# A change to a kernel

A Trainium2 kernel in Tile. Each change is traced through the code before it is run; then its result is given, and at the end why.

## The inputs

From the reference program:

~~~python
D_MODEL = 1024
BATCH = 1
SEQ = 1024
DEPTH = 1
DEC_BATCH = 1
DEC_SEQ = 1024
PAST_LEN = 128
N_META = 16
GRID_W = 64
HEAD_DIM = 64
N_Q_HEADS = 8
N_KV_HEADS = 2
ATTN_WIDTH = N_Q_HEADS * HEAD_DIM
KV_WIDTH = N_KV_HEADS * HEAD_DIM
LRU_WIDTH = D_MODEL - ATTN_WIDTH
LRU_BLOCKS = 8
LRU_BLOCK_W = LRU_WIDTH // LRU_BLOCKS
IN_WIDTH = ATTN_WIDTH + 2 * KV_WIDTH + 2 * LRU_WIDTH
CONV_W = 4
CONV_LEFT = 2
LRU_C = 8.0
ROPE_AXIS_DIM = HEAD_DIM // 2
ROPE_THETA = 10000.0
Q_BLOCK = 128
FFN_HIDDEN = -(-8 * D_MODEL // (3 * 256)) * 256
EPS = 1e-6
kernel_name = "hymba_griffin_axial_gqa_encoder"
_drawn_inputs = setup_inputs
def setup_inputs(seed: int = 0) -> dict:
    key = jax.random.key(seed)
    ks = jax.random.split(key, 24)
    f32 = jnp.float32
    nrm = lambda k, shape, scale: scale * jax.random.normal(k, shape, f32)
    gain = lambda k, shape: 1.0 + 0.02 * jax.random.normal(k, shape, f32)
    u = jax.random.uniform(ks[14], (DEPTH, 2, LRU_WIDTH), f32, minval=0.9, maxval=0.999)
    s = u ** (1.0 / LRU_C)
    lru_lam = jnp.log(s) - jnp.log1p(-s)
    return {
        "x_prompt": jax.random.normal(ks[0], (BATCH, SEQ, D_MODEL), f32),
        "x_sample": jax.random.normal(ks[1], (DEC_BATCH, DEC_SEQ, D_MODEL), f32),
        "meta_tokens": nrm(ks[2], (N_META, D_MODEL), 1.0),
        "norm_mix_g": gain(ks[3], (DEPTH, D_MODEL)),
        "w_in": nrm(ks[4], (DEPTH, D_MODEL, IN_WIDTH), D_MODEL ** -0.5),
        "q_norm_g": gain(ks[5], (DEPTH, HEAD_DIM)),
        "k_norm_g": gain(ks[6], (DEPTH, HEAD_DIM)),
        "conv_w": nrm(ks[7], (DEPTH, CONV_W, LRU_WIDTH), CONV_W ** -0.5),
        "conv_b": nrm(ks[8], (DEPTH, LRU_WIDTH), 0.01),
        "lru_w_a": nrm(ks[9], (DEPTH, 2, LRU_BLOCKS, LRU_BLOCK_W, LRU_BLOCK_W), LRU_BLOCK_W ** -0.5),
        "lru_b_a": nrm(ks[10], (DEPTH, 2, LRU_WIDTH), 0.01),
        "lru_w_x": nrm(ks[11], (DEPTH, 2, LRU_BLOCKS, LRU_BLOCK_W, LRU_BLOCK_W), LRU_BLOCK_W ** -0.5),
        "lru_b_x": nrm(ks[12], (DEPTH, 2, LRU_WIDTH), 0.01),
        "lru_lam": lru_lam,
        "attn_out_g": gain(ks[15], (DEPTH, ATTN_WIDTH)),
        "lru_out_g": gain(ks[16], (DEPTH, LRU_WIDTH)),
        "w_out": nrm(ks[17], (DEPTH, D_MODEL, D_MODEL), D_MODEL ** -0.5),
        "norm_ffn_g": gain(ks[18], (DEPTH, D_MODEL)),
        "w_gate_up": nrm(ks[19], (DEPTH, D_MODEL, 2 * FFN_HIDDEN), D_MODEL ** -0.5),
        "w_down": nrm(ks[20], (DEPTH, FFN_HIDDEN, D_MODEL), FFN_HIDDEN ** -0.5),
        "final_norm_g": gain(ks[21], (D_MODEL,)),
    }
def setup_inputs(seed=0):
    import zlib
    import numpy as np
    out = dict(_drawn_inputs(seed))
    spreads = {}
    factors = {'q_norm_g': 4.66,
     'k_norm_g': 4.675,
     'lru_b_a': 21.95,
     'lru_b_x': 8.0,
     'attn_out_g': 14.993,
     'lru_out_g': 15.025,
     'norm_ffn_g': 5.18,
     'final_norm_g': 7.489}
    for name, (base, spread) in spreads.items():
        noise = np.random.default_rng([zlib.crc32(name.encode()), seed]).standard_normal(out[name].shape)
        drawn = base * np.exp(spread * noise) if base else spread * noise
        out[name] = __import__('jax').numpy.asarray(drawn.astype(out[name].dtype))
    for name, factor in factors.items():
        out[name] = (out[name] * factor).astype(out[name].dtype)
    return out
~~~

## The kernel

This version passes the check below. Parts that the changes do not touch are left out, as marked.

~~~python
from contextlib import ExitStack
import concourse.bass as bass
import concourse.tile as tile
from concourse import mybir
from concourse._compat import with_exitstack
from concourse.masks import make_identity
F32 = mybir.dt.float32
F32R = mybir.dt.float32r
AF = mybir.ActivationFunctionType
ALU = mybir.AluOpType
AX = mybir.AxisListType
PSUM = bass.MemoryType.PSUM
P = 128
D = 1024
KD = D // P
NT = 1024
TT = NT // P
NM = 16
L = NT + NM
HD = 64
NH = 8
NKV = 2
LW = 512
CT = LW // P
HID = 2816
NHT = HID // P
EPS = 1e-6
LRU_C = 8.0
K_AT = 3
TK = 1.1
GELU_A = 0.044715
GELU_S = 0.7978845608028654
NEG = -3.0e38
class Engine:
    COST = {
        "act": lambda op, n, a: 0.06 + n * 0.00087,
        "dve": lambda op, n, a: 0.07 + n * (0.00052 if op in ("tensor_copy", "tensor_scalar", "memset") else 0.00104),
        "pool": lambda op, n, a: 0.10 + n * (0.165 if ALU.pow in a else 0.0012 if op == "tensor_copy" else 0.00225),
        "pe": lambda op, n, a: max(0.107, n * 0.000417),
    }
    def __init__(self, eng, kind, plan):
        self.eng, self.kind, self.plan, self.free = eng, kind, plan, 0.0
    def __getattr__(self, op):
        fn = getattr(self.eng, op)
        if op == "dma_start":
            return fn
        def emit(*args, **kw):
            r = fn(*args, **kw)
            out = kw.get("out", args[0] if args else None)
            n = 1
            for d in out.shape[1:]:
                n *= d
            cost = self.COST[self.kind](op, n, args)
            plan = self.plan
            if self.kind == "pe":
                plan.now += cost
            else:
                other = plan.dep if plan.by is not self else 0.0
                self.free = max(self.free, plan.now, other) + cost
                plan.dep, plan.by = self.free + 0.1, self
                plan.end = max(plan.end, plan.dep)
            return r
        return emit
class Plan:
    def __init__(self):
        self.now = self.dep = self.end = 0.0
        self.by = None
        self.tasks = []
    def spawn(self, g, wait=0.0):
        self.tasks.append([self.now + wait, g])
        return g
    def tick(self, us=0.0):
        self.now += us
        for e in list(self.tasks):
            if e[0] <= self.now + 1e-6:
                self.dep = self.end = 0.0
                self.by = None
                try:
                    wait = next(e[1])
                    e[0] = max(self.now + 0.2, self.end) if wait is None else self.now + wait
                except StopIteration:
                    self.tasks.remove(e)
        self.dep = self.end = 0.0
    def live(self, *gs):
        return any(e[1] is g for e in self.tasks for g in gs)
    def wait_for(self, cond):
        while not cond():
            self.now = max(self.now, min(e[0] for e in self.tasks))
            self.tick()
    def finish(self, *gs):
        self.wait_for(lambda: not self.live(*gs))
    def drain(self):
        while self.tasks:
            self.finish(*[e[1] for e in self.tasks])
@with_exitstack
def hymba_kernel(ctx, tc, ins, outs, dbg=None):
# ... lines 97 to 101 left out
    spawn, tick, live, wait_for, finish, drain = (
        plan.spawn, plan.tick, plan.live, plan.wait_for, plan.finish, plan.drain)
    sb = ctx.enter_context(tc.tile_pool(name="sb", bufs=1))
    ctx.enter_context(tc.manual_schedule())
    def slot(tag, shape, dt=F32, name=None):
        return sb.tile(shape, dt, tag=tag, name=name or tag)
    def fv(ap):
        return ap.bitcast(F32)
    def dump(name, ap):
        if dbg is not None and name in dbg:
            sync.dma_start(out=dbg[name], in_=ap)
    idf = sb.tile([P, P], F32, name="idf")
    make_identity(nc, idf)
    ones2 = sb.tile([P, 2], F32, name="ones2")
    dve.memset(ones2, 1.0)
    onec = ones2[:, 0:1]
    negh = sb.tile([P, TT], F32, name="negh")
    dve.memset(negh, -0.5)
    sm = ctx.enter_context(tc.tile_pool(name="sm", bufs=4))
    ropeC = {n: sb.tile([P, TT, HD], F32, name="ropeC" + n) for n in "qk"}
    ropeS = {n: sb.tile([P, TT, HD], F32, name="ropeS" + n) for n in "qk"}
    gk_b = sb.tile([P, HD], F32, name="gk_b")
    meta_lru = sb.tile([P, CT, NM], F32, name="meta_lru")
    convw = sb.tile([P, CT, 4], F32, name="convw")
    convb = sb.tile([P, CT], F32, name="convb")
    hb_a = sb.tile([P, 2, CT], F32, name="hb_a")
    hb_x = sb.tile([P, 2, CT], F32, name="hb_x")
    c2 = sb.tile([P, 2, CT], F32, name="c2")
    c2n = sb.tile([P, 2, CT], F32, name="c2n")
    c2d = sb.tile([P, 2, CT], F32, name="c2d")
    g_att = sb.tile([P, CT], F32, name="g_att")
    g_lru = sb.tile([P, CT], F32, name="g_lru")
    kmeta = sb.tile([NM, P], F32, name="kmeta")
    vmeta = sb.tile([NM, NKV, P], F32R, name="vmeta")
    def bcast_rows(ap, n=P):
        return ap[None, :].to_broadcast([n, ap.shape[0]])
# ... lines 138 to 162 left out
    def setup_lru():
# ... lines 164 to 176 left out
        dve.tensor_scalar(hb_x, hb_x, 0.5, None, ALU.mult)
        w = lambda i: arena[:, 264 + 8 * i:272 + 8 * i].rearrange("p (d c) -> p d c", d=2)
        ab, e, t, t2, acc, mx = (w(i) for i in range(6))
        dve.scalar_tensor_tensor(ab, lam, -1.0, lam, ALU.mult, ALU.max)
# ... lines 181 to 196 left out
    def rstd(src_ss, n, width, cols=1):
        ms = sm.tile([P, cols], F32, tag=f"ms{cols}", name="ms")
        pool.tensor_scalar(ms[:n], src_ss, 1.0 / width, EPS, ALU.mult, ALU.add)
        r = sm.tile([P, cols], F32, tag=f"rs{cols}", name="rs")
        pool.tensor_tensor(r[:n], ms[:n], negh[:n, :cols], ALU.pow)
        return r
    class WStream:
        def __init__(self, items, lo_eng):
            self.items = items
            self.n_load = 0
            self.n_split = 0
            self.raw = {}
            self.out = {}
            self.lo_eng = lo_eng
        def load(self):
            i = self.n_load
            if i >= len(self.items):
                return
            self.n_load += 1
            raw = slot(f"wr{i % 2}", [P, 4, 256], name="wraw")
            for dst, src in self.items[i]:
                sync.dma_start(out=raw[:, :, dst], in_=src)
            self.raw[i] = raw
        def split(self):
            i = self.n_split
            if i >= len(self.items):
                return
            self.n_split += 1
            raw = self.raw.pop(i)
            hi = slot(f"wh{i % 2}", [P, 4, 256], F32R, name="whi")
            lo = slot(f"wl{i % 2}", [P, 4, 256], F32R, name="wlo")
            act.copy(hi, raw)
            self.lo_eng(i).tensor_tensor(lo, raw, fv(hi), ALU.subtract)
            self.out[i] = (hi, lo)
        def prime(self, n_split=1):
            self.load()
            self.load()
            for _ in range(n_split):
                self.split()
        def take(self, i, ahead=True):
            if ahead:
                while self.n_split < min(i + 2, len(self.items)):
                    self.split()
                    self.load()
            return self.out.pop(i)
    def wcols(w, kh, c0, n):
        return w[kh * 512:(kh + 1) * 512, c0:c0 + n].rearrange("(k p) c -> p k c", p=P)
    def mm3(out, lh, ll, rh, rl, first, last):
        pe.matmul(out, lhsT=lh, rhs=rh, start=first, stop=False)
        pe.matmul(out, lhsT=lh, rhs=rl, start=False, stop=False)
        pe.matmul(out, lhsT=ll, rhs=rh, start=False, stop=last)
    def chain(*gs):
        for g in gs:
            yield from g
    S_Q = [f"s{i}" for i in range(4)]
    S_Z = [f"s{i}" for i in range(4, 8)]
    S_K, S_C, S_CH, S_CL, S_XIN, S_GW, S_GR = (f"s{i}" for i in range(10, 17))
# ... lines 254 to 256 left out
    def norm_task(src, dst, g_b, n):
        ss = sm.tile([P, 1], F32, tag="ss", name="ss")
        act.activation(dst[:n], src[:n], AF.Square, accum_out=ss[:n])
        r = rstd(ss[:n], n, D)
        yield 1.5
        dve.scalar_tensor_tensor(dst[:n], src[:n], r[:n], g_b[:n], ALU.mult, ALU.mult)
    def trans_half(mk, xn, xs, c0, n, hf):
        tp = mk([P, 4, P], "tp")
        for i in range(4):
            k = hf * 4 + i
            pe.transpose(tp[:, i, :n], xn[:n, k * P:(k + 1) * P], idf[:n, :n])
        hi, lo = xs[hf][:, :, c0:c0 + n], xs[2 + hf][:, :, c0:c0 + n]
        act.copy(hi, tp[:, :, :n])
        dve.tensor_tensor(lo, tp[:, :, :n], fv(hi), ALU.subtract)
    class Trunk:
        pass
    def p1_begin(T, b):
        T.x = ins["x"][b]
# ... lines 275 to 281 left out
        for c0 in (512, 256):
            for kh in range(2):
                items.append([(slice(0, 256), wcols(w_in, kh, c0, 256))])
        T.ws = WStream(items, lambda i: pool if 2 <= i < 10 else dve)
        T.xs = [slot(t, [P, 4, L], F32R, name="xs" + t) for t in X4]
        T.g = sm.tile([P, D], F32, tag="rope", name="gmix", bufs=1)
        T.xt = {}
        T.xn = {}
        T.xt_tags = [S_CH, S_CL] + ([S_K] if b == 0 else [])
        T.xn_tags = [S_XIN, S_GW] + (["V"] if b == 0 else [])
        T.nbuf = len(T.xt_tags)
    def xload(T, t):
        T.xt[t] = slot(T.xt_tags[t % T.nbuf], [P, D], name="xt")
        sync.dma_start(out=T.xt[t], in_=T.x[t * P:(t + 1) * P, :])
    def xnorm(T, t):
        T.xn[t] = slot(T.xn_tags[t % T.nbuf], [P, D], name="xn")
        yield from norm_task(T.xt.pop(t), T.xn[t], T.g, P)
        if t + T.nbuf < TT:
            xload(T, t + T.nbuf)
    def xprep(T, mk, gap):
        nx = spawn(xnorm(T, 0))
        for t in range(TT):
            while live(nx):
                yield
            if t + 1 < TT:
                nx = spawn(xnorm(T, t + 1))
            for hf in range(2):
                trans_half(mk, T.xn[t], T.xs, NM + t * P, P, hf)
                yield gap
            T.ready = t + 1
    def p1(T, b):
        T.st = ExitStack()
        ps = T.ps = T.st.enter_context(tc.tile_pool(name="ps", bufs=1, space=PSUM))
        st = ExitStack()
        ps_a = st.enter_context(tc.tile_pool(name="ps_a", bufs=1, space=PSUM))
        T.tset, T.ti = (0, 1, 2), 0
        def bank(tag, shape, name):
            return (ps_a if tag[0] == "a" else ps).tile(shape, F32, tag=tag, name=name)
        def bank_t(shape, name):
            T.ti += 1
            return bank(f"t{T.tset[T.ti % len(T.tset)]}", shape, name)
        T.bank, T.bank_t = bank, bank_t
        ws, xs = T.ws, T.xs
        def xk(k):
            return xs[k // 4][:, k % 4], xs[2 + k // 4][:, k % 4]
        qtok = [slot(S_Q[i], [P, 2, 512], name=f"qtok{i}") for i in range(4)]
        def norm_rope(ps, dst, C, S, nt, H, tags, prev, done):
            n = nt * H * HD
            act.activation(dst, ps, AF.Square)
            ss = sm.tile([P, nt * H], F32, tag=f"ssh{nt * H}", name="ssh")
            dve.tensor_reduce(ss.rearrange("p (t h) -> p t h", t=nt), dst.rearrange("p t (h d) -> p t h d", d=HD),
                              AX.X, ALU.add)
            r = rstd(ss, P, HD, nt * H)
            yield 2.0 + 0.17 * nt * H
            while live(*prev):
                yield
            tmp = slot(tags, [P, D], name="ropet")
            xnn, sq = tmp[:, 0:n], tmp[:, 512:512 + n]
            for t in range(nt):
                dve.tensor_tensor(
                    xnn[:, t * H * HD:(t + 1) * H * HD].rearrange("p (h d) -> p h d", d=HD),
                    ps[:, t, :].rearrange("p (h d) -> p h d", d=HD),
                    r[:, t * H:(t + 1) * H][:, :, None].to_broadcast([P, H, HD]), ALU.mult)
            done.append(1)
            def swapped(eng, bb):
                for t in range(nt):
                    sl = slice(t * H * HD, (t + 1) * H * HD)
                    xv = xnn[:, sl].rearrange("p (h a b c) -> p h a b c", a=2, b=2, c=16)
                    sv = sq[:, sl].rearrange("p (h a b c) -> p h a b c", a=2, b=2, c=16)
                    Sv = S[:, t].rearrange("p (a b c) -> p a b c", a=2, b=2)
                    eng.tensor_tensor(
                        sv[:, :, :, bb, :], xv[:, :, :, 1 - bb, :],
                        Sv[:, :, bb, :][:, None].to_broadcast([P, H, 2, 16]), ALU.mult)
            swapped(dve, 1)
            yield 0.4 * nt
            pool.tensor_tensor(
                dst.rearrange("p t (h d) -> p t h d", d=HD), xnn.rearrange("p (t h d) -> p t h d", t=nt, d=HD),
                C[:, :, None, :].to_broadcast([P, nt, H, HD]), ALU.mult)
            swapped(pool, 0)
            yield 2.4 * n / 512
            dve.tensor_tensor(dst, dst, sq.rearrange("p (t d) -> p t d", t=nt), ALU.add)
        r_tasks, r_done, live_c = [], {}, {}
        def q_post(ps, t, nt, qc, tags):
            yield from norm_rope(ps, qtok[t // 2][:, t % 2:t % 2 + nt, qc * 256:(qc + 1) * 256],
                                 ropeC["q"][:, t:t + nt, :], ropeS["q"][:, t:t + nt, :], nt, 4,
                                 tags[len(r_tasks) % 2], r_tasks[-2:-1], r_done.setdefault((qc, t), []))
        def kv_post(ps, t, nt, tags):
            vs = ps[:, :, 128:256].rearrange("p t (v d) -> p t v d", v=NKV)
            act.copy(vst[:, t:t + nt, :, 0:HD], vs)
            dve.tensor_tensor(vst[:, t:t + nt, :, HD:P], vs, fv(vst[:, t:t + nt, :, 0:HD]), ALU.subtract)
            yield from norm_rope(ps[:, :, 0:128], ktok[:, t:t + nt, :], ropeC["k"][:, t:t + nt, :],
                                 ropeS["k"][:, t:t + nt, :], nt, NKV, tags[len(r_tasks) % 2], r_tasks[-2:-1],
                                 r_done.setdefault((2, t), []))
        def kv_meta_post(kp):
            vs = kp[:, 128:256].rearrange("p (v d) -> p v d", v=NKV)
            act.copy(vmeta[:, :, 0:HD], vs)
            dve.tensor_tensor(vmeta[:, :, HD:P], vs, fv(vmeta[:, :, 0:HD]), ALU.subtract)
            tmp = T.arena[:NM, 7424:7680]
            act.copy(tmp[:, 128:256], kp[:, 0:128])
            act.activation(tmp[:, 0:128], tmp[:, 128:256], AF.Square)
            ss = sm.tile([P, NKV], F32, tag="ssh2", name="ssh")
            dve.tensor_reduce(ss[:NM], tmp[:, 0:128].rearrange("p (h d) -> p h d", d=HD), AX.X, ALU.add)
            r = rstd(ss[:NM], NM, HD, NKV)
            yield 2.0
            for v in range(NKV):
                dve.scalar_tensor_tensor(
                    kmeta[:, v * HD:(v + 1) * HD], tmp[:, 128 + v * HD:128 + (v + 1) * HD],
                    r[:NM, v:v + 1], gk_b[:NM], ALU.mult, ALU.mult)
        def conv_done(ct):
            wait_for(lambda: ct in live_c)
            finish(live_c[ct])
        def tok_half(ps, c0, n, wh, wl, hf, first, last):
            for k in range(4):
                xh, xl = xk(hf * 4 + k)
                mm3(ps, xh[:, c0:c0 + n], xl[:, c0:c0 + n], wh[:, k, :], wl[:, k, :],
                    first and k == 0, last and k == 3)
        def tok_mm(wbase, order, post, ready=None, meta=None, mid=None):
            banks = []
            if meta:
                T.tset = (0, 1)
                mp = bank("t2", [NM, 256], "mp")
            for kh in range(2):
                wh, wl = ws.take(wbase + kh)
                for t in range(TT):
                    i = t // 2
                    if kh == 0 and t % 2 == 0:
                        if ready:
                            ready(order[i])
                        banks.append(bank(order[i], [P, 2, 256], "qp"))
                    tok_half(banks[i][:, t % 2, :], NM + t * P, P, wh, wl, kh,
                             kh == 0 and t % 2 == 0, kh == 1 and t % 2 == 1)
                    if t % 2 == 1 and kh == 1:
                        conv_done(CT - 1)
                        r_tasks.append(spawn(post(banks[i], t - 1)))
                    tick()
                    if mid:
                        mid(kh, t)
                if meta:
                    tok_half(mp, 0, NM, wh, wl, kh, kh == 0, kh == 1)
            if meta:
                r_tasks.append(spawn(meta(mp)))
                T.tset = (0, 1, 2)
        w0, w1 = ws.take(0, False), ws.take(1, False)
        def xm_task():
            xm = slot(S_C, [P, D], name="xm")
            xmn = slot("H", [P, D], name="xmn")
            sync.dma_start(out=xm[:NM], in_=ins["meta_tokens"])
            yield 3.0
            yield from norm_task(xm, xmn, T.g, NM)
            yield 1.5
            for hf in range(2):
                trans_half(bank_t, xmn, xs, 0, NM, hf)
        if b == 0:
            n0, n1 = xnorm(T, 0), xnorm(T, 1)
            for g in (n0, n1, n0, n1):
                next(g, None)
            xm = spawn(xm_task(), 12.0)
            rp, lr = spawn(setup_rope()), spawn(setup_lru())
        for t in range(TT + 1):
            if b == 0 and t + 2 < TT:
                nx = spawn(xnorm(T, t + 2))
            kp = bank(f"d{t % 2}", [P, 1, 256], "qp0")
            for hf in range(2):
                if b == 0 and t < TT:
                    trans_half(bank_t, T.xn[t], xs, NM + t * P, P, hf)
                tick()
                if t:
                    tok_half(kp[:, 0], NM + (t - 1) * P, P, *(w0, w1)[hf], hf, hf == 0, hf == 1)
                tick()
            if t:
                if b == 0:
                    finish(rp)
                r_tasks.append(spawn(q_post(kp, t - 1, 1, 0, S_Z[0:2])))
            if b == 0 and t < TT:
                finish(nx)
        if b == 0:
            finish(xm, lr)
        r0_tasks = list(r_tasks)
        ktok = slot(S_K, [P, TT, P], name="ktok")
        vst = slot("V", [P, TT, NKV, P], F32R, name="vst")
        arena = T.arena = slot("H", [P, 8192], name="arena")
        z = {}
        NB_ = L + NT
        la, lv, lw = (arena[:, i * NB_:(i + 1) * NB_] for i in range(3))
        ltr = [arena[:, 3 * NB_ + 512 * i:3 * NB_ + 512 * (i + 1)] for i in range(2)]
        gwr = slot(S_GR, [P, 4, P], name="gwr")
        pool.memset(gwr, 0.0)
        xin = slot(S_XIN, [P, L + 4], name="xin")
        pool.memset(xin[:, 0:2], 0.0)
        pool.memset(xin[:, L + 2:L + 3], 0.0)
        cs = slot(S_C, [P, L], name="c")
        ch = slot(S_CH, [P, L], F32R, name="ch")
        cl = slot(S_CL, [P, L], F32R, name="cl")
        gwt = slot(S_GW, [P, 2, 4, P], F32R, name="gwt")
        cnt = [0]
        def gw_load(ct):
            for e in range(2):
                for i, nm in enumerate(("lru_w_a", "lru_w_x")):
                    sync.dma_start(
                        out=gwr[e * 64:(e + 1) * 64, 2 * i:2 * i + 2, e * 64:(e + 1) * 64],
                        in_=ins[nm][0, :, 2 * ct + e].rearrange("d i j -> i d j"))
        def gate_task(ct, d, c0, c1):
            n = c1 - c0
            o = c0 if d == 0 else NT + c0
            if n == NM:
                tr = arena[:, 8192 - NM:]
            else:
                tr = ltr[cnt[0] % 2]
                cnt[0] += 1
            a, v, w_ = la[:, o:o + n], lv[:, o:o + n], lw[:, o:o + n]
            for i, (dst, hb) in enumerate(((tr, hb_a), (v, hb_x))):
                gp = bank_t([P, 512], "gp")
                m = 2 * i + d
                mm3(gp[:, :n], gwt[:, 0, m, :], gwt[:, 1, m, :], ch[:, c0:c1], cl[:, c0:c1], True, True)
                act.activation(dst, gp[:, :n], AF.Tanh, scale=0.5, bias=hb[:, d, ct:ct + 1])
            yield 2.0
            act.activation(a, tr, AF.Exp, scale=c2[:, d, ct:ct + 1], bias=c2[:, d, ct:ct + 1])
            act.activation(tr, tr, AF.Tanh, scale=c2n[:, d, ct:ct + 1], bias=c2n[:, d, ct:ct + 1])
            if ct < CT - 1:
                pool.tensor_tensor(w_, a, a, ALU.mult)
            else:
                act.activation(w_, a, AF.Square)
            dve.scalar_tensor_tensor(v, v, 1.0, cs[:, c0:c1], ALU.add, ALU.mult)
            yield 2.4
            dve.scalar_tensor_tensor(w_, w_, 1.0, tr, ALU.add, ALU.mult)
        def conv_task(ct):
            act.copy(gwt[:, 0], gwr)
            pool.tensor_tensor(gwt[:, 1], gwr, fv(gwt[:, 0]), ALU.subtract)
            if ct + 1 < CT:
                gw_load(ct + 1)
            dve.tensor_scalar(cs, xin[:, 0:L], convw[:, ct, 0:1], convb[:, ct:ct + 1], ALU.mult, ALU.add)
            dve.scalar_tensor_tensor(cs, xin[:, 1:1 + L], convw[:, ct, 1:2], cs, ALU.mult, ALU.add)
            yield 1.5
            dve.scalar_tensor_tensor(cs, xin[:, 2:2 + L], convw[:, ct, 2:3], cs, ALU.mult, ALU.add)
            dve.scalar_tensor_tensor(cs, xin[:, 3:3 + L], convw[:, ct, 3:4], cs, ALU.mult, ALU.add)
            yield 2.0
        sf, sr = slice(0, L), slice(L, NB_)
        live_f, live_r, live_g, live_z = {}, {}, {}, {}
        def lru_task(ct):
            while ct and live(*live_g[ct - 1]):
                yield
            live_c[ct] = spawn(conv_task(ct))
            yield
            while live(live_c[ct]):
                yield
            act.copy(ch, cs)
            dve.tensor_tensor(cl, cs, fv(ch), ALU.subtract)
            yield 2.0
            live_g[ct] = []
            for i, (d, c0, c1) in enumerate([(0, 0, NM), (0, NM, NM + 512), (0, NM + 512, L),
                                             (1, NM + 512, L), (1, NM, NM + 512)]):
                if ct and i == 0:
                    while live(live_f[ct - 1]):
                        yield
                if ct and i == 3:
                    while live(live_r[ct - 1]):
                        yield
                while i > 2 and live(live_g[ct][i - 2]):
                    yield
                live_g[ct].append(spawn(gate_task(ct, d, c0, c1)))
                if i:
                    yield 2.4
            while live(*live_g[ct]):
                yield
            yield 0.6
            for sg in (sf, sr):
                act.activation(lw[:, sg], lw[:, sg], AF.Sqrt)
            yield 2.4
            rec = sm.tile([P, NT], F32, tag="rope", name="rec", bufs=1)
            def fwd():
                dve.tensor_tensor(lv[:, sf], lv[:, sf], lw[:, sf], ALU.mult)
                dve.tensor_tensor_scan(lv[:, 0:NM], la[:, 0:NM], lv[:, 0:NM], 0.0, ALU.mult, ALU.add)
                yield 1.2
                dve.tensor_tensor_scan(rec, la[:, NM:L], lv[:, NM:L], lv[:, NM - 1:NM], ALU.mult, ALU.add)
            def rev():
                yield 2.4
                dve.tensor_tensor(lv[:, sr], lv[:, sr], lw[:, sr], ALU.mult)
                yield 1.2
                dve.tensor_tensor_scan(lv[:, sr][:, ::-1], la[:, sr][:, ::-1], lv[:, sr][:, ::-1], 0.0,
                                       ALU.mult, ALU.add)
                yield 2.4
                (pool if ct < CT - 1 else dve).tensor_tensor(rec, rec, lv[:, sr], ALU.add)
            live_f[ct] = spawn(fwd())
            live_r[ct] = spawn(rev())
            yield
            while live(live_f[ct], live_r[ct], *live_z[ct]):
                yield
            yield 2.5
            dve.scalar_tensor_tensor(z[ct], z[ct], 0.25, rec, ALU.mult, ALU.mult)
        def gelu_task(ct, o, r0):
            t = z[ct][:, r0:r0 + 512]
            act.activation(t, o, AF.Square)
            dve.tensor_scalar(t, t, GELU_A, 1.0, ALU.mult, ALU.add)
            dve.tensor_tensor(t, o, t, ALU.mult)
            yield 1.8
            act.activation(t, t, AF.Tanh, scale=GELU_S)
            dve.scalar_tensor_tensor(t, t, 1.0, o, ALU.add, ALU.mult)
        lin_chunks = [(0, 348), (348, 694), (694, L)] if b == 0 else [(NM, NM + 512), (NM + 512, L)]
        def lru_mm(ct, wbase):
            pin = [bank(f"a{i}", [P, 512], "pin") for i in range(len(lin_chunks))]
            pg = [bank(f"d{i}", [P, 512], "pg") for i in range(2)]
            accs = [(pin[i][:, :c1 - c0], 0, c0, c1) for i, (c0, c1) in enumerate(lin_chunks)]
            accs += [(pg[i], 128, NM + 512 * i, NM + 512 * (i + 1)) for i in range(2)]
            for kh in range(2):
                wh, wl = ws.take(wbase + kh)
                for ai, (o, w0, c0, c1) in enumerate(accs):
                    for k in range(4):
                        kk = kh * 4 + k
                        xh, xl = xk(kk)
                        mm3(o, wh[:, k, w0:w0 + P], wl[:, k, w0:w0 + P], xh[:, c0:c1], xl[:, c0:c1],
                            kk == 0, kk == KD - 1)
                        if k == 1:
                            tick()
                    if kh == 1:
                        if ct:
                            conv_done(ct - 1)
                        if w0 == 0:
                            act.copy(xin[:, 2 + c0:2 + c1], o)
                            if ai == 0:
                                if b == 0:
                                    pool.tensor_copy(meta_lru[:, ct, :], xin[:, 2:2 + NM])
                                else:
                                    pool.tensor_copy(xin[:, 2:2 + NM], meta_lru[:, ct, :])
                        else:
                            if ct not in z:
                                finish(*r0_tasks)
                                z[ct] = slot(S_Z[ct], [P, NT], name=f"z{ct}")
                            live_z.setdefault(ct, []).append(spawn(gelu_task(ct, o, c0 - NM)))
                    tick()
        def z_task():
            zw = T.zw = [slot(t, [P, CT, NT], F32R, name="zw") for t in ("XH0", "XL0")]
            zs = T.zs = slot("wl0", [P, NT], name="zs")
            zq = slot("wh0", [P, NT], name="zq")
            for ct in range(CT):
                while live(lru_tasks[ct]):
                    yield
                act.mul(zw[0][:, ct], z[ct], g_lru[:, ct:ct + 1])
                dve.scalar_tensor_tensor(zw[1][:, ct], z[ct], g_lru[:, ct:ct + 1], fv(zw[0][:, ct]),
                                         ALU.mult, ALU.subtract)
                act.activation(zs if ct == 0 else zq, z[ct], AF.Square)
                if ct:
                    pool.tensor_tensor(zs, zs, zq, ALU.add)
                T.n_z = ct + 1
                yield 1.5
            T.h = slot("H", [P, TT, D], name="h")
            for t in range(TT):
                sync.dma_start(out=T.h[:, t, :], in_=T.x[t * P:(t + 1) * P, :])
        def k_prep():
            while live(*kv_tasks) or live(*live_g[CT - 1]):
                yield
            T.kh = kh_ = [slot(t, [P, L], F32R, name="kh") for t in (S_C, S_CH)]
            T.kl = kl_ = [slot(t, [P, L], F32R, name="kl") for t in (S_CL, S_GW)]
            for c0 in (0, 512, 1024):
                n = min(512, L - c0)
                tp = bank_t([P, 512], "ktp")
                if n == 512:
                    for i in range(4):
                        pe.transpose(tp[:, i * P:(i + 1) * P], ktok[:, c0 // P + i, :], idf)
                else:
                    pe.transpose(tp[:, :NM], kmeta, idf[:NM, :NM])
                for v in range(NKV):
                    src = tp[v * HD:(v + 1) * HD, :n]
                    same = slice(v * HD, (v + 1) * HD)
                    other = slice((1 - v) * HD, (2 - v) * HD)
                    act.copy(kh_[v][same, c0:c0 + n], src)
                    act.copy(kh_[v][other, c0:c0 + n], src)
                    dve.tensor_tensor(kl_[v][same, c0:c0 + n], src, fv(kh_[v][same, c0:c0 + n]), ALU.subtract)
                    act.copy(kl_[v][other, c0:c0 + n], fv(kl_[v][same, c0:c0 + n]))
                yield 1.0
        lru_tasks = []
        gw_load(0)
        for ct in range(CT):
            lru_mm(ct, 2 + 2 * ct)
            lru_tasks.append(spawn(lru_task(ct), 1.0))
        T.n_z = 0
        def kv_ready(o):
            if o[0] == "d":
                finish(*live_z[CT - 1][int(o[1]):int(o[1]) + 1])
        def q_ready(o):
            if o == "d1":
                finish(*live_z[CT - 1])
            else:
                wait_for(lambda: r_done.get((2, {"a0": 0, "d0": 2, "a1": 4}[o])))
        def q_mid(kh, t):
            if kh == 0 and t == TT - 1:
                T.z_task = spawn(z_task())
            if kh == 1 and t == K_AT:
                T.k_task = spawn(k_prep())
        tok_mm(10, ("a0", "d0", "a1", "a2"), lambda ps, t: kv_post(ps, t, 2, (S_XIN, S_GR)), kv_ready,
               meta=kv_meta_post if b == 0 else None)
        kv_tasks = list(r_tasks)
        tok_mm(12, ("d1", "d0", "a0", "a1"), lambda ps, t: q_post(ps, t, 2, 1, (S_XIN, S_GR)), q_ready, mid=q_mid)
        finish(T.k_task)
        finish(*r_tasks)
        st.close()
        T.vst, T.qtok = vst, qtok
    def attention(T, b):
        vst, qtok, kh_, kl_ = T.vst, T.qtok, T.kh, T.kl
        bank, bank_t = T.bank, T.bank_t
        T.tset = (0, 1)
        wait_for(lambda: T.n_z >= 3)
        S = T.st.enter_context(tc.tile_pool(name="ps_s", bufs=1, space=PSUM)).tile([P, 3, 512], F32, name="S")
        dve.memset(S[:, 2, 346:348], NEG)
        def out_block(aw, wt, t, c0, n, r, tmp=None):
            op = bank("d1", [P, 512], "op")[:, :n]
            cs_ = slice(c0, c0 + n)
            for ct in range(CT):
                a_h, a_l = aw(ct)
# ... lines 690 to 700 left out
        def wl_raw(ck):
            raw = slot(f"wr{ck % 2}", [P, CT, 256], name="wlraw")
            sync.dma_start(out=raw, in_=w_out[LW:, ck * 256:(ck + 1) * 256].rearrange("(k p) c -> p k c", p=P))
            return raw
        def wl_split(ck, raw):
            hi = slot(("wh1", "s7")[ck % 2], [P, CT, 256], F32R, name="wLh")
            lo = slot(("wl1", "wl0")[ck % 2], [P, CT, 256], F32R, name="wLl")
            act.copy(hi, raw)
            pool.tensor_tensor(lo, raw, fv(hi), ALU.subtract)
            wl_t[ck] = (hi, lo)
        def out_l():
            raws = [wl_raw(0), wl_raw(1)]
            while live(T.z_task):
                yield
            sp = bank("t2", [P, TT, 2], "sp")
            for t in range(TT):
                pe.matmul(sp[:, t, :], lhsT=T.zs[:, t * P:(t + 1) * P], rhs=ones2, start=True, stop=True)
            ssl = sm.tile([P, TT], F32, tag="ssl", name="ssl")
# ... lines 719 to 725 left out
            for ck in range(4):
                hi, lo = wl_t[ck]
                for t in range(TT):
                    yield from out_block(
                        lambda ct: (T.zw[0][:, ct, t * P:(t + 1) * P], T.zw[1][:, ct, t * P:(t + 1) * P]),
                        lambda ct: (hi[:, ct, :], lo[:, ct, :]), t, ck * 256, 256, rl[:, t:t + 1])
                if ck < 2:
                    wl_split(ck + 2, raws[ck])
# ... lines 734 to 741 left out
        T.l_done = False
        def wa_raw(ct):
            raw = slot(f"wr{ct % 2}", [P, D], name="woraw")
            sync.dma_start(out=raw, in_=w_out[ct * P:(ct + 1) * P, :])
            return raw
        def wa_task():
            raws = [wa_raw(0), wa_raw(1)]
            while not T.l_done:
                yield
            wa.extend(slot(t, [P, CT, D], F32R, name="wA") for t in ("XH0", "XL0"))
            for ct in range(CT):
                act.copy(wa[0][:, ct], raws[ct])
                (dve, pool)[ct % 2].tensor_tensor(wa[1][:, ct], raws[ct], fv(wa[0][:, ct]), ALU.subtract)
                if ct + 2 < CT:
                    raws.append(wa_raw(ct + 2))
                yield 2.0
        NSUB = 4 * NH * 2
        later = []
        def qs_prep(qb, pr):
            tp = bank("t2", [P, 256], "qtp")
            for s in range(2):
                pe.transpose(tp[:, s * P:(s + 1) * P], qtok[qb][:, s, pr * P:(pr + 1) * P], idf)
            e, o = qs_t[:, pr % 2, 0, :], qs_t[:, pr % 2, 1, :]
            act.copy(e[0:64], tp[0:64])
            act.copy(o[64:128], tp[64:128])
            later.append(lambda: dve.tensor_tensor(e[64:128], tp[0:64], fv(e[0:64]), ALU.subtract))
            later.append(lambda: dve.tensor_tensor(o[0:64], tp[64:128], fv(o[64:128]), ALU.subtract))
        KC = [(0, 348), (347, 348), (694, 346)]
        p_t = {}
        nm_t = {}
        def scores(j):
            hh, s = (j // 2) % NH, j % 2
            v = hh // 4
            q = qs_t[:, (hh // 2) % 2, hh % 2, s * P:(s + 1) * P]
            for c, (k0, n) in enumerate(KC):
                pe.matmul(S[:, c, :n], lhsT=q, rhs=kh_[v][:, k0:k0 + n], start=True, stop=False)
                pe.matmul(S[:, c, :n], lhsT=q, rhs=kl_[v][:, k0:k0 + n], start=False, stop=True)
        def rowmax(j):
            m3 = sm.tile([P, 4], F32, tag="m3", name="m3")
            for c in range(3):
                dve.tensor_reduce(m3[:, c:c + 1], S[:, c, :347], AX.X, ALU.max)
            dve.tensor_reduce(m3[:, 3:4], m3[:, 0:3], AX.X, ALU.max, negate=True)
            nm_t[j] = m3
        def expo(j):
            nm = nm_t.pop(j)[:, 3:4]
            pt = slot(p_tags[j % 4], [P, 3 * 347], name="pexp")
            ssum = sm.tile([P, 1], F32, tag="ssum", name="ssum")
            act.activation(pt.rearrange("p (a b) -> p a b", a=3), S[:, :, :347], AF.Exp, bias=nm, accum_out=ssum)
            p_t[j] = (pt, ssum)
        def normalise(j):
            pt, ssum = p_t[j]
            r = sm.tile([P, 1], F32, tag="rsum", name="rsum")
            dve.reciprocal(r, ssum)
            pool.tensor_tensor(pt[:, :L], pt[:, :L], r.to_broadcast([P, L]), ALU.mult)
        def p_trans(j, part):
            u = (j // 2) % 2
            pt = p_t[j][0]
            cols = slice((j % 2) * P, (j % 2 + 1) * P)
            tp = bank_t([P, 4, P], "ptp")
            for i in range(4):
                k = part * 4 + i
                pe.transpose(tp[:, i, :], pt[:, k * P:(k + 1) * P], idf)
            ks = slice(part * 4, part * 4 + 4)
            hi, lo = pt_b[u][:, 0, ks, cols], pt_b[u][:, 1, ks, cols]
            act.copy(hi, tp)
            later.append(lambda: dve.tensor_tensor(lo, tp, fv(hi), ALU.subtract))
        def p_trans_meta(hd):
            u = hd % 2
            tp = bank("t2", [NM, 256], "ptmp")
            for s in range(2):
                pe.transpose(tp[:, s * P:(s + 1) * P], p_t.pop(2 * hd + s)[0][:, NT:L], idf)
            act.copy(pt_m[:, u, 0, :], tp)
            later.append(lambda: dve.tensor_tensor(pt_m[:, u, 1, :], tp, fv(pt_m[:, u, 0, :]), ALU.subtract))
        at_t = {}
        def pv(hd):
# ... lines 817 to 819 left out
            if hh == 0:
                at_t[qb] = slot(("wh0", "s0", "s1", "wh0")[qb], [P, CT, 256], name="attnT")
            o = bank("d0", [P, 256], "pvo")
            for k in range(TT):
                for s in range(2):
# ... lines 825 to 836 left out
        def out_a(qb):
# ... lines 838 to 850 left out
            yield
            sp = bank("t2", [P, 2, 2], "spa")
            for s in range(2):
                pe.matmul(sp[:, s, :], lhsT=asq[:, 0, s * P:(s + 1) * P], rhs=ones2, start=True, stop=True)
            ssa = sm.tile([P, 2], F32, tag="ssa", name="ssa")
            dve.tensor_copy(ssa, sp[:, :, 0])
            ra = rstd(ssa, P, LW, 2)
            for s in range(2):
                for hf in range(2):
                    yield from out_block(
                        lambda ct: (ah[:, ct, s * P:(s + 1) * P], al[:, ct, s * P:(s + 1) * P]),
                        lambda ct: (wa[0][:, ct, hf * 512:hf * 512 + 512], wa[1][:, ct, hf * 512:hf * 512 + 512]),
                        qb * 2 + s, hf * 512, 512, ra[:, s:s + 1], oat)
            T.a_done = qb + 1
        T.n_pv = T.a_begun = T.a_done = T.n_x2 = T.n_sub = 0
        def fill():
            yield from out_l()
            while len(wa) == 0 or live(T.wa_task):
                yield
            for qb in range(4):
                while T.n_pv < (qb + 1) * NH:
                    yield
                yield from out_a(qb)
        x2 = T.x2 = []
        X2S = ["s2", "s0", "s1", "s3", S_C, S_GW, S_XIN, S_GR]
        X2_FREE = [lambda: T.a_done > 0, lambda: T.a_begun > 1, lambda: T.a_done > 1 and T.a_begun > 2,
                   lambda: T.a_done > 1 and T.n_sub > 60] + [lambda: T.a_done > 2 and T.n_sub >= NSUB] * 2 + \
                  [lambda: T.a_done > 3] * 2
        def x2norm():
            while T.a_done < 1:
                yield
            g2 = sm.tile([P, D], F32, tag="rope", name="gffn", bufs=1)
# ... lines 883 to 895 left out
        def flush():
            for f in later:
                f()
            later.clear()
        flush()
        for j in range(-1, NSUB + 2):
# ... lines 902 to 906 left out
            flush()
            tick(TK)
            if j == 1:
                pt_b.extend(slot(t, [P, 2, TT, 256], F32R, name="pt") for t in ("XH1", "XL1"))
# ... lines 911 to 913 left out
            if j + 1 < NSUB:
                expo(j + 1)
            tick(TK)
            if j >= 3 and j % 2 == 1:
                pvs = pv((j - 3) // 2)
# ... lines 919 to 927 left out
            T.n_sub = j + 2
            tick(TK)
        for _ in pvs:
            pass
# ... lines 932 to 944 left out
        T.n_early = len(early)
        dump(f"h1{b}", T.h)
        T.st.close()
    def ffn(T, b, nxt):
# ... lines 949 to 951 left out
        ps_g = st.enter_context(tc.tile_pool(name="ps_g", bufs=5, space=PSUM))
        ps_d = st.enter_context(tc.tile_pool(name="ps_d3", bufs=3, space=PSUM))
        ws = T.ws2
        xs = [T.x2s[0], slot("XH0", [P, 4, NT], F32R, name="x2XH0"), T.x2s[1], slot("XL0", [P, 4, NT], F32R, name="x2XL0")]
        def x2t(hf, ts):
            for t in ts:
                wait_for(lambda: T.n_x2 > t)
                trans_half(lambda sh, nm: ps_d.tile(sh, F32, tag="d", name=nm), T.x2[t], xs, t * P, P, hf)
                yield
# ... lines 961 to 975 left out
        def gu(t, side=iter(())):
            accs = [ps_g.tile([P, 512], F32, tag="g", name="gu") for _ in range(4)]
# ... lines 978 to 999 left out
        def down(ts, tmps=None):
            for t in range(TT):
                for hf in range(2):
                    op = ps_d.tile([P, 512], F32, tag="d", name="dn")
# ... lines 1004 to 1016 left out
        def final(t):
            ss = sm.tile([P, 2], F32, tag="ssf", name="ssf")
            for hf in range(2):
                jk = ps_g.tile([P, 512], F32, tag="g", name="jk")
                act.activation(jk, h[:, t, hf * 512:hf * 512 + 512], AF.Square, accum_out=ss[:, hf:hf + 1])
            pool.tensor_tensor(ss[:, 0:1], ss[:, 0:1], ss[:, 1:2], ALU.add)
            r = rstd(ss[:, 0:1], P, D)
            yield 2.5
            dve.scalar_tensor_tensor(h[:, t, :], h[:, t, :], r, gf_b, ALU.mult, ALU.mult)
            sync.dma_start(out=out[t * P:(t + 1) * P, :], in_=h[:, t, :])
# ... lines 1027 to 1049 left out
        if nxt is not None:
# ... lines 1051 to 1057 left out
            spawn(xprep(nxt, lambda sh, nm: ps_g.tile(sh, F32, tag="g", name=nm), 0.8))
# ... lines 1059 to 1064 left out
    def ffn_stream(T):
        wgu = ins["w_gate_up"][0]
        items = []
        for t in range(NHT):
            for kh in range(2):
# ... lines 1070 to 1072 left out
                ])
        T.ws2 = WStream(items, lambda i: pool if i % 2 else dve)
        T.ws2.load()
        T.ws2.load()
        T.ws2.split()
    trunks = [Trunk(), Trunk()]
    for T in trunks:
        T.ffn_begin = lambda T=T: ffn_stream(T)
    T = trunks[0]
    p1_begin(T, 0)
# ... lines 1083 to 1096 left out
_INS = ['meta_tokens', 'norm_mix_g', 'w_in', 'q_norm_g', 'k_norm_g', 'conv_w', 'conv_b',
        'lru_w_a', 'lru_b_a', 'lru_w_x', 'lru_b_x', 'lru_lam', 'attn_out_g', 'lru_out_g', 'w_out',
        'norm_ffn_g', 'w_gate_up', 'w_down', 'final_norm_g']
def rope_tables():
    import numpy as np
    freqs = 10000.0 ** (-np.arange(0, 32, 2, dtype=np.float64) / 32.0)
    t = np.arange(NT)
    row = (t // 64)[:, None] * freqs
    col = (t % 64)[:, None] * freqs
    c = np.concatenate([np.cos(row), np.cos(row), np.cos(col), np.cos(col)], axis=1)
    s = np.concatenate([-np.sin(row), np.sin(row), -np.sin(col), np.sin(col)], axis=1)
    return np.stack([c, s]).astype(np.float32)
def build(inputs, dbg_shapes=None):
    import numpy as np
    import concourse.bacc as bacc
    nc = bacc.Bacc("TRN2", target_bir_lowering=False, num_devices=1)
    arrays, ins = {}, {}
    def put(name, a):
        a = np.ascontiguousarray(a)
        arrays[name] = a
        return nc.dram_tensor(name, a.shape, mybir.dt.from_np(a.dtype), kind="ExternalInput").ap()
    xs = [put("in_x_prompt", inputs["x_prompt"]), put("in_x_sample", inputs["x_sample"])]
    ins["x"] = [a[0] for a in xs]
    for n in _INS:
        ins[n] = put("in_" + n, inputs[n])
    ins["rope"] = put("in_rope", rope_tables())
    outs = [nc.dram_tensor(f"out_{i}", (1, NT, D), F32, kind="ExternalOutput").ap()[0] for i in range(2)]
    dbg = {n: nc.dram_tensor(n, s, F32, kind="ExternalOutput").ap() for n, s in (dbg_shapes or {}).items()}
    with tile.TileContext(nc) as tc:
        hymba_kernel(tc, ins, outs, dbg)
    return nc, arrays
def kernel(**inputs):
    from concourse.bass_utils import run_bass_kernel_spmd
    nc, arrays = build(inputs)
    r = run_bass_kernel_spmd(nc, [arrays], core_ids=[0])
    return tuple(r.results[0][f"out_{i}"] for i in range(2))
~~~

## The check

Each version is built for the chip and then run in the instruction-level simulator with its race detector on. The run must end, and the outputs must be finite and agree with the reference within bounds. A version can fail by a data race, a semaphore race, a deadlock, NaN or inf, wrong values, a read of memory that it has not written, or a refusal by the build. The simulator fills memory that was never written with NaN and refuses most reads of bytes that still belong to an earlier tile. Tile gives a tile its slot at its first write; tiles of one tag take their slots in the order in which the code first writes them, while other ready work may be reordered; a deadlock over slots is found when the kernel is built.

## Change 1, to the kernel above

~~~diff
--- before.py
+++ after.py
@@ -27,7 +27,7 @@
 EPS = 1e-6
 LRU_C = 8.0
 K_AT = 3
-TK = 1.1
+TK = 0.0
 GELU_A = 0.044715
 GELU_S = 0.7978845608028654
 NEG = -3.0e38
@@ -332,7 +332,7 @@
             dve.tensor_reduce(ss.rearrange("p (t h) -> p t h", t=nt), dst.rearrange("p t (h d) -> p t h d", d=HD),
                               AX.X, ALU.add)
             r = rstd(ss, P, HD, nt * H)
-            yield 2.0 + 0.17 * nt * H
+            yield
             while live(*prev):
                 yield
             tmp = slot(tags, [P, D], name="ropet")
@@ -353,12 +353,12 @@
                         sv[:, :, :, bb, :], xv[:, :, :, 1 - bb, :],
                         Sv[:, :, bb, :][:, None].to_broadcast([P, H, 2, 16]), ALU.mult)
             swapped(dve, 1)
-            yield 0.4 * nt
+            yield
             pool.tensor_tensor(
                 dst.rearrange("p t (h d) -> p t h d", d=HD), xnn.rearrange("p (t h d) -> p t h d", t=nt, d=HD),
                 C[:, :, None, :].to_broadcast([P, nt, H, HD]), ALU.mult)
             swapped(pool, 0)
-            yield 2.4 * n / 512
+            yield
             dve.tensor_tensor(dst, dst, sq.rearrange("p (t d) -> p t d", t=nt), ALU.add)
         r_tasks, r_done, live_c = [], {}, {}
         def q_post(ps, t, nt, qc, tags):
@@ -382,7 +382,7 @@
             ss = sm.tile([P, NKV], F32, tag="ssh2", name="ssh")
             dve.tensor_reduce(ss[:NM], tmp[:, 0:128].rearrange("p (h d) -> p h d", d=HD), AX.X, ALU.add)
             r = rstd(ss[:NM], NM, HD, NKV)
-            yield 2.0
+            yield
             for v in range(NKV):
                 dve.scalar_tensor_tensor(
                     kmeta[:, v * HD:(v + 1) * HD], tmp[:, 128 + v * HD:128 + (v + 1) * HD],
@@ -494,7 +494,7 @@
                 m = 2 * i + d
                 mm3(gp[:, :n], gwt[:, 0, m, :], gwt[:, 1, m, :], ch[:, c0:c1], cl[:, c0:c1], True, True)
                 act.activation(dst, gp[:, :n], AF.Tanh, scale=0.5, bias=hb[:, d, ct:ct + 1])
-            yield 2.0
+            yield
             act.activation(a, tr, AF.Exp, scale=c2[:, d, ct:ct + 1], bias=c2[:, d, ct:ct + 1])
             act.activation(tr, tr, AF.Tanh, scale=c2n[:, d, ct:ct + 1], bias=c2n[:, d, ct:ct + 1])
             if ct < CT - 1:
@@ -502,7 +502,7 @@
             else:
                 act.activation(w_, a, AF.Square)
             dve.scalar_tensor_tensor(v, v, 1.0, cs[:, c0:c1], ALU.add, ALU.mult)
-            yield 2.4
+            yield
             dve.scalar_tensor_tensor(w_, w_, 1.0, tr, ALU.add, ALU.mult)
         def conv_task(ct):
             act.copy(gwt[:, 0], gwr)
@@ -511,10 +511,10 @@
                 gw_load(ct + 1)
             dve.tensor_scalar(cs, xin[:, 0:L], convw[:, ct, 0:1], convb[:, ct:ct + 1], ALU.mult, ALU.add)
             dve.scalar_tensor_tensor(cs, xin[:, 1:1 + L], convw[:, ct, 1:2], cs, ALU.mult, ALU.add)
-            yield 1.5
+            yield
             dve.scalar_tensor_tensor(cs, xin[:, 2:2 + L], convw[:, ct, 2:3], cs, ALU.mult, ALU.add)
             dve.scalar_tensor_tensor(cs, xin[:, 3:3 + L], convw[:, ct, 3:4], cs, ALU.mult, ALU.add)
-            yield 2.0
+            yield
         sf, sr = slice(0, L), slice(L, NB_)
         live_f, live_r, live_g, live_z = {}, {}, {}, {}
         def lru_task(ct):
@@ -526,7 +526,7 @@
                 yield
             act.copy(ch, cs)
             dve.tensor_tensor(cl, cs, fv(ch), ALU.subtract)
-            yield 2.0
+            yield
             live_g[ct] = []
             for i, (d, c0, c1) in enumerate([(0, 0, NM), (0, NM, NM + 512), (0, NM + 512, L),
                                              (1, NM + 512, L), (1, NM, NM + 512)]):
@@ -540,40 +540,40 @@
                     yield
                 live_g[ct].append(spawn(gate_task(ct, d, c0, c1)))
                 if i:
-                    yield 2.4
+                    yield
             while live(*live_g[ct]):
                 yield
-            yield 0.6
+            yield
             for sg in (sf, sr):
                 act.activation(lw[:, sg], lw[:, sg], AF.Sqrt)
-            yield 2.4
+            yield
             rec = sm.tile([P, NT], F32, tag="rope", name="rec", bufs=1)
             def fwd():
                 dve.tensor_tensor(lv[:, sf], lv[:, sf], lw[:, sf], ALU.mult)
                 dve.tensor_tensor_scan(lv[:, 0:NM], la[:, 0:NM], lv[:, 0:NM], 0.0, ALU.mult, ALU.add)
-                yield 1.2
+                yield
                 dve.tensor_tensor_scan(rec, la[:, NM:L], lv[:, NM:L], lv[:, NM - 1:NM], ALU.mult, ALU.add)
             def rev():
-                yield 2.4
+                yield
                 dve.tensor_tensor(lv[:, sr], lv[:, sr], lw[:, sr], ALU.mult)
-                yield 1.2
+                yield
                 dve.tensor_tensor_scan(lv[:, sr][:, ::-1], la[:, sr][:, ::-1], lv[:, sr][:, ::-1], 0.0,
                                        ALU.mult, ALU.add)
-                yield 2.4
+                yield
                 (pool if ct < CT - 1 else dve).tensor_tensor(rec, rec, lv[:, sr], ALU.add)
             live_f[ct] = spawn(fwd())
             live_r[ct] = spawn(rev())
             yield
             while live(live_f[ct], live_r[ct], *live_z[ct]):
                 yield
-            yield 2.5
+            yield
             dve.scalar_tensor_tensor(z[ct], z[ct], 0.25, rec, ALU.mult, ALU.mult)
         def gelu_task(ct, o, r0):
             t = z[ct][:, r0:r0 + 512]
             act.activation(t, o, AF.Square)
             dve.tensor_scalar(t, t, GELU_A, 1.0, ALU.mult, ALU.add)
             dve.tensor_tensor(t, o, t, ALU.mult)
-            yield 1.8
+            yield
             act.activation(t, t, AF.Tanh, scale=GELU_S)
             dve.scalar_tensor_tensor(t, t, 1.0, o, ALU.add, ALU.mult)
         lin_chunks = [(0, 348), (348, 694), (694, L)] if b == 0 else [(NM, NM + 512), (NM + 512, L)]
@@ -622,7 +622,7 @@
                 if ct:
                     pool.tensor_tensor(zs, zs, zq, ALU.add)
                 T.n_z = ct + 1
-                yield 1.5
+                yield
             T.h = slot("H", [P, TT, D], name="h")
             for t in range(TT):
                 sync.dma_start(out=T.h[:, t, :], in_=T.x[t * P:(t + 1) * P, :])
@@ -647,7 +647,7 @@
                     act.copy(kh_[v][other, c0:c0 + n], src)
                     dve.tensor_tensor(kl_[v][same, c0:c0 + n], src, fv(kh_[v][same, c0:c0 + n]), ALU.subtract)
                     act.copy(kl_[v][other, c0:c0 + n], fv(kl_[v][same, c0:c0 + n]))
-                yield 1.0
+                yield
         lru_tasks = []
         gw_load(0)
         for ct in range(CT):
~~~

### Trace

1. Diff in order.
- `TK = 1.1` becomes 0.0: the three `tick(TK)` calls per attention sub-step no longer advance `plan.now`.
- `norm_rope`: three timed yields become bare. It touches the `ps` bank (`d0`/`d1` first, then `a*`/`d*`), the `ropet` slot and `qtok`/`ktok`.
- `kv_meta_post`: one yield, between the rstd and the write of `kmeta`.
- `gate_task`, `conv_task`, `lru_task`, `fwd`, `rev`, `gelu_task`: bare yields around `la`/`lv`/`lw`, `ltr`, `xin`, `cs`, `ch`/`cl`, `rec`, `z`, and banks `t*`, `d0`, `d1`.
- `z_task` and `k_prep`: one yield each.
No operand, shape or tag changes. The order in which instructions are emitted can change.

2. What a bare yield means. `e[0] = max(self.now + 0.2, self.end) if wait is None`. `end` is the modelled finish of what that step emitted, queue backlog (`self.free`) included. A timed yield ignored the backlog. A bare one can therefore fire earlier on idle engines and later on loaded ones. Tile derives semaphores from the emitted order, so a reorder shows as a wrong order of values or as a slot cycle on in-order queues.

3. Does `rev` add `rec` before `fwd` writes it? Both are spawned together, `fwd` first. `fwd` step 1 ends at E1 on DVE. `rev` step 1 emits nothing (+0.2), and its step 2 puts a multiply on the same DVE queue, ending at E2 > E1. When `rev` step 3 is due, `fwd` is already due and earlier in the list. The add is one step later still. Closed by the monotone `self.free`.

4. Do gates overwrite `ltr`? Gates 1 to 4 use 0,1,0,1. Gate 3 waits for gate 1 and gate 4 for gate 2 by `while i > 2 and live(live_g[ct][i - 2])`. Gate 0 uses `arena[:, 8176:8192]`, beyond 3·2064+1024 = 7216. Across `ct`, `live_g[ct - 1]`, `live_f` and `live_r` are tested. Closed.

5. `rec` has tag `rope`, bufs=1. The next `rec` is written only after gates 3 and 4 of the next `ct`, which wait on `live_r`. The multiply reading the old `rec` needs two short polls after that. Closed by the intervening steps.

6. `xin` and `ch` overwrites: `conv_done(ct - 1)` precedes the copy into `xin`, and `lru_task` waits on `live_g[ct - 1]`. Second-half q banks wait on `r_done`. `kmeta` is read in `k_prep` behind `while live(*kv_tasks)`. These are conditions, not times.

7. Which reads are protected by time alone? In the first loop of `p1`, `kp = bank(f"d{t % 2}", ...)` has one buffer per tag and no `r_done` wait. `norm_rope` reads `ps` again in its second step, after `while live(*prev)`. The bank written at iteration t is written again at t+2, between that iteration's first and second tick. If the second read is emitted too late, PE waits on a DVE read. If the DVE queue already holds `trans_half`'s `lo` subtraction of a later transpose, that subtraction waits on PE behind the blocked matmul: a cycle.

8. Timing before the change, b = 0. An iteration is 8 transposes plus 24 matmuls at 0.107: 3.43 µs, with ticks at 0.43, 1.71, 2.14 and 3.43. Step 1 runs at 0.43. The wait is 2.0+0.17·4 = 2.68, so step 2 runs at 3.43. Then +0.4 gives the tick at 3.86, and +1.2 gives 5.14. Each task finishes before the next needs to start step 2 at 6.86. No drift, whatever the backlog.

9. Timing after. Without backlog carried over from earlier work, step 1 on PE-paced time ends near 2.9, so step 2 still runs at 3.43. DVE by then holds two `lo` subtractions (0.6 each) and the 1024-wide norm multiply (1.13), with `free` near 4.5. The `xnn` and `swapped` writes end near 5.1, so step 3 lands at 5.14 or 5.57 instead of 3.86.

10. Pool at step 3: the next task's step 1 (at 3.86) has already queued its four-column `pow` (0.1+0.66), ending near 6.7 because it waits for ACT and DVE. `xnorm`'s rstd (about 0.37) follows it. The step 3 pool work (0.68+0.39) then ends near 8.1, so step 4 runs at 8.57, the second tick of the iteration after. The next task's second step, held by `live(*prev)`, moves from 6.86 to 8.57.

11. Is 8.57 already too late? The reusing matmul is emitted just before that tick, the read at that tick, before the next `trans_half`. On these numbers that one still resolves. The next link starts half an iteration late and again pays a DVE wait, a Pool wait and tick rounding, a sum near or above 3.43. Over eight iterations a further slip of one tick puts the `xnn` read behind a `lo` subtraction that needs PE. The kernel is emitted under `tc.manual_schedule()`, which keeps each engine's instructions in the emitted order, so nothing passes the blocked entry. `setup_rope` and `setup_lru` are left out and can only add backlog; `finish(rp)` may add ticks that help.

12. A second timed place: `gelu_task` reads `o` in d0/d1 after its yield, and the next `lru_mm` rewrites d0 about 5 µs later. Here backlog is small, so the new wait is likely short enough. Likewise `T.tset = (0, 1, 2)` is restored before `kv_meta_post` has emitted its reads of `t2`; a gate earlier in the list taking `t2` in that tick would form the same cycle, and faster gates shift this timing. It stays possible, not shown.

13. `TK = 0.0`: ticks still occur and PE cost still moves `now`. `X2_FREE`, `T.n_pv`, `T.l_done` and `live(T.wa_task)` guard slots by condition. `wh0` is reused by `at_t[3]` after `out_a(0)`; the deciding lines are partly left out.

14. Weighing: values keep their order where conditions hold, and Tile orders accesses, so races and wrong values are unlikely. The exposed fault is a slot cycle over `d0`/`d1` in the first projection loop, then `t2` at the meta hand-over. The schedule estimate is approximate, so a pass remains possible. The forecast is a deadlock found at build.

Verdict before the run: it deadlocks (chance of passing: 36 in 100).

### Result

The version deadlocked.

~~~text
DeadlockException: Deadlock detected!
Tile qp0_311 (needed by I-333, InstMatmult from kernel.py::48) is waiting for a slot of tag 'd1' of pool 'ps' (bufs=1); all of that tag's slots are held by qp0_194.
If the tiles on a line above must be live at the same time, raise bufs= for their tag or give some of them another tag.
  line 1130, in kernel: nc, arrays = build(inputs)
  line 1125, in build: with tile.TileContext(nc) as tc:
~~~

## Trying a fix

Step 7 found it. The matmul I-333 needs `qp0_311` while `qp0_194` holds the one `d1` slot, two iterations apart. Its release sits in the delayed second step of `norm_rope`. The repair tried here waits for `r_done` before reuse; the unguarded reuses of step 12 get waits too.

~~~diff
--- before.py
+++ after.py
@@ -365,5 +365,5 @@
             yield from norm_rope(ps, qtok[t // 2][:, t % 2:t % 2 + nt, qc * 256:(qc + 1) * 256],
                                  ropeC["q"][:, t:t + nt, :], ropeS["q"][:, t:t + nt, :], nt, 4,
-                                 tags[len(r_tasks) % 2], r_tasks[-2:-1], r_done.setdefault((qc, t), []))
+                                 tags[len(r_tasks) % 2], r_tasks[-3:-1], r_done.setdefault((qc, t), []))
         def kv_post(ps, t, nt, tags):
             vs = ps[:, :, 128:256].rearrange("p t (v d) -> p t v d", v=NKV)
@@ -421,4 +421,5 @@
             if meta:
                 r_tasks.append(spawn(meta(mp)))
+                tick()
                 T.tset = (0, 1, 2)
         w0, w1 = ws.take(0, False), ws.take(1, False)
@@ -441,4 +442,6 @@
             if b == 0 and t + 2 < TT:
                 nx = spawn(xnorm(T, t + 2))
+            if t > 2:
+                wait_for(lambda: r_done.get((0, t - 3)))
             kp = bank(f"d{t % 2}", [P, 1, 256], "qp0")
             for hf in range(2):
@@ -586,4 +589,6 @@
                 wh, wl = ws.take(wbase + kh)
                 for ai, (o, w0, c0, c1) in enumerate(accs):
+                    if kh == 0 and w0:
+                        finish(*(live_z[ct - 1] if ct else r0_tasks))
                     for k in range(4):
                         kk = kh * 4 + k
@@ -680,5 +685,5 @@
         bank, bank_t = T.bank, T.bank_t
         T.tset = (0, 1)
-        wait_for(lambda: T.n_z >= 3)
+        wait_for(lambda: T.n_z >= CT)
         S = T.st.enter_context(tc.tile_pool(name="ps_s", bufs=1, space=PSUM)).tile([P, 3, 512], F32, name="S")
         dve.memset(S[:, 2, 346:348], NEG)
~~~

Every `d0`/`d1` reuse in the first loop and in `lru_mm` now follows the last emitted read. The extra tick emits the `t2` reads before other tasks may take that bank. The wider `prev` covers the tag repeated after the meta task, and `n_z >= CT` puts the last use of `zq` before `at_t`. All waits are on tasks that progress alone, and no memory is added. The risk is a timing dependence in left-out attention or feed-forward lines, exposed by `TK = 0.0`. Chance of passing: 77 in 100.

The patched version passed the check.

The run passes, so the five hunks together clear the deadlock; the patched version was not run on a chip. The third hunk, the wait on `r_done`, puts the last read of the named `d1` tile before the reuse by condition. The other four were not tested alone, so none is proven needed. The `n_z >= CT` wait and the early `finish(*r0_tasks)` add order. The bare yields and `TK = 0.0` all stay. No further place to mend shows in the printed lines.

## Why change 1 failed

The rule comes from the code (bufs=1, emission order kept on every engine by `tc.manual_schedule()`): the next tile of a tag gets its slot only after the last emitted access (here a read) of the tile before it, so that read must not stand in its queue behind work that waits for the next tile's first write. Emitting the read before that write is enough. A read emitted later can still resolve, as step 11 says, if nothing ahead of it waits for that write.

Before the change only time gave this order. Waits of 2.68, 0.4 and 1.2 µs, which ignored the backlog, placed the `xnn` multiply ahead of the reusing matmul. In the patched version `r_done` does it: iteration t-2 handles token tile t-3, and `done.append(1)` follows the multiply.

On a chip. The build stops while the instructions are being ordered, so no program exists and nothing reaches a chip.

The trace in hindsight. Step 7 decided it, and the message confirms tag `d1` and the `qp0` tiles. Step 11's slip to a failing tick was an estimate.

Step 6 is false: "Second-half q banks wait on `r_done`" holds for a0, d0 and a1; `d1` uses `finish(*live_z[CT - 1])`.

On step 12's gelu doubt: the failing build stopped on a `qp0` tile, and the patched version adds a wait before that bank is rewritten.

Step 12's `t2` doubt is real in the code but was not reached by the failing run. The patched version closes it with a `tick()` before `T.tset` is restored.

Step 13 partly rested on left-out lines. It named `wh0` for `at_t[3]`, but not the earlier hand-over from `zq` to `at_t[0]`, where `T.n_z >= 3` leaves the last use of `zq` to time.

To carry over. When timed yields in an emission scheduler become backlog-driven, find every tag with one buffer, in PSUM or SBUF, whose last use follows a yield. Check that a condition, not only a delay, puts that use before the next tile's first write, or that nothing ahead of the use in its queue waits for that write.
